# A change to a kernel

A Trainium2 kernel in Tile. Each change is traced through the code before it is run; then its result is given, and at the end why.

## The inputs

From the reference program:

~~~python
D_MODEL = 1024
BATCH = 1
SEQ = 512
DEPTH = 1
HEAD_DIM = 64
NSA_HEADS = 8
NSA_KV_GROUPS = 2
NSA_HPG = NSA_HEADS // NSA_KV_GROUPS
NSA_WIDTH = NSA_HEADS * HEAD_DIM
NSA_KV_WIDTH = NSA_KV_GROUPS * HEAD_DIM
CMP_LEN = 32
CMP_STRIDE = 16
CMP_HIDDEN = 2 * HEAD_DIM
SLC_BLOCK = 64
SLC_TOPN = 16
WINDOW = 512
MOBA_HEADS = 8
MOBA_WIDTH = MOBA_HEADS * HEAD_DIM
MOBA_BLOCK = 256
MOBA_TOPK = 3
TOTAL_HEADS = NSA_HEADS + MOBA_HEADS
Q_CHUNK = 32
RMS_EPS = 1e-6
COL_WIDTHS = (NSA_WIDTH, 6 * NSA_KV_WIDTH, 3 * NSA_HEADS, NSA_WIDTH, 3 * MOBA_WIDTH, MOBA_WIDTH, 2 * D_MODEL)
IN_COLS = NSA_WIDTH + 6 * NSA_KV_WIDTH + 3 * NSA_HEADS + NSA_WIDTH + 3 * MOBA_WIDTH + MOBA_WIDTH + 2 * D_MODEL
kernel_name = 'hybrid_nsa_moba_gated_block'
_drawn_inputs = setup_inputs
def setup_inputs(seed: int = 0) -> dict:
    key = jax.random.key(seed)
    ks = jax.random.split(key, 13)
    def nrm(k, shape, s):
        return jax.random.normal(k, shape, jnp.float32) * s
    return {
        'x': nrm(ks[0], (BATCH, SEQ, D_MODEL), 1.0),
        'norm_pre': 1.0 + nrm(ks[1], (DEPTH, D_MODEL), 0.1),
        'w_in': nrm(ks[2], (DEPTH, D_MODEL, IN_COLS), D_MODEL ** -0.5),
        'cmp_pe_k': nrm(ks[3], (DEPTH, CMP_LEN, HEAD_DIM), 0.1),
        'cmp_w1_k': nrm(ks[4], (DEPTH, CMP_LEN, HEAD_DIM, CMP_HIDDEN), (CMP_LEN * HEAD_DIM) ** -0.5),
        'cmp_w2_k': nrm(ks[5], (DEPTH, CMP_HIDDEN, HEAD_DIM), CMP_HIDDEN ** -0.5),
        'cmp_pe_v': nrm(ks[6], (DEPTH, CMP_LEN, HEAD_DIM), 0.1),
        'cmp_w1_v': nrm(ks[7], (DEPTH, CMP_LEN, HEAD_DIM, CMP_HIDDEN), (CMP_LEN * HEAD_DIM) ** -0.5),
        'cmp_w2_v': nrm(ks[8], (DEPTH, CMP_HIDDEN, HEAD_DIM), CMP_HIDDEN ** -0.5),
        'w_branch_a': nrm(ks[9], (DEPTH, NSA_WIDTH, D_MODEL), NSA_WIDTH ** -0.5),
        'w_branch_b': nrm(ks[10], (DEPTH, MOBA_WIDTH, D_MODEL), MOBA_WIDTH ** -0.5),
        'w_o': nrm(ks[11], (DEPTH, D_MODEL, D_MODEL), D_MODEL ** -0.5),
        'norm_post': 1.0 + nrm(ks[12], (DEPTH, D_MODEL), 0.1),
    }
def setup_inputs(seed=0):
    import zlib
    import numpy as np
    out = dict(_drawn_inputs(seed))
    spreads = {}
    factors = {'cmp_pe_k': 8.0}
    for name, (base, spread) in spreads.items():
        noise = np.random.default_rng([zlib.crc32(name.encode()), seed]).standard_normal(out[name].shape)
        drawn = base * np.exp(spread * noise) if base else spread * noise
        out[name] = __import__('jax').numpy.asarray(drawn.astype(out[name].dtype))
    for name, factor in factors.items():
        out[name] = (out[name] * factor).astype(out[name].dtype)
    return out
~~~

## The kernel

This version passes the check below.

~~~python
from contextlib import ExitStack
import numpy as np
import concourse.bass as bass
import concourse.tile as tile
from concourse import mybir
from concourse.masks import make_identity
from concourse._compat import with_exitstack
F32 = mybir.dt.float32
F32R = mybir.dt.float32r
AF = mybir.ActivationFunctionType
ALU = mybir.AluOpType
PSUM = bass.MemoryType.PSUM
T = 512
D = 1024
HD = 64
KT = D // 128
NT = T // 128
G, P = 2, 4
NB = 31
BIG = 1.0e30
EPS = 1e-6
C_QA, C_KC, C_KS, C_VS, C_KW, C_VW = 0, 512, 768, 896, 1024, 1152
C_ZA, C_QB, C_KB, C_VB, C_ZB, C_MG = 1304, 1816, 2328, 2840, 3352, 3864
SLOPES = [float(s) for s in (2.0 ** (-8.0 * np.arange(1, 17) / 16)).astype(np.float32)]
SL_A, SL_B = SLOPES[0::2], SLOPES[1::2]
PO = [None, 0, 256, 640]
TO = {0: 0, 3: 512, 1: 640, 2: 1024}
TQ0 = {0: 0, 1: 1, 2: 2, 3: 2}
@with_exitstack
def hybrid_block(ctx, tc, x, norm_pre, w_in, pe_k, w1_k, w2_k, pe_v, w1_v, w2_v,
                 w_a, w_b, w_o, norm_post, out):
    nc = tc.nc
    x, out = x[0], out[0]
    norm_pre, norm_post = norm_pre[0], norm_post[0]
    w_in, w_a, w_b, w_o = w_in[0], w_a[0], w_b[0], w_o[0]
    pe = {"k": pe_k[0], "v": pe_v[0]}
    w1 = {"k": w1_k[0], "v": w1_v[0]}
    w2 = {"k": w2_k[0], "v": w2_v[0]}
    act, dve, pool, pe_eng = nc.scalar, nc.vector, nc.gpsimd, nc.tensor
    def enter(**kw):
        return ctx.enter_context(tc.tile_pool(**kw))
    const = enter(name="const", bufs=1)
    wraw = enter(name="wraw", bufs=2)
    wspl = enter(name="wspl", bufs=3)
    psum = enter(name="psum", bufs=2, space=PSUM)
    s4 = enter(name="s4", bufs=12)
    zp = enter(name="zp", bufs=4)
    small = enter(name="small", bufs=2)
    def ps(tag, name):
        return psum.tile([128, 512], F32, tag=tag, bufs={"t": 3, "o": 1}.get(tag, 2), name=name)
    def s4tile(name):
        return s4.tile([128, 1024], F32R, tag="s4", name=name)
    mm = pe_eng.matmul
    def f(ap):
        return ap.bitcast(F32)
    def bc_row(v):
        return bass.AP(tensor=v.tensor, offset=v.offset, ap=[[0, 128], [1, D]])
    uh = const.tile([128, KT, T], F32R, name="uh")
    ul = const.tile([128, KT, T], F32R, name="ul")
    ident = const.tile([128, 128], F32, name="ident")
    warmup = s4.tile([128, 1024], F32R, tag="s4", name="warmup")
    dve.memset(f(warmup[:, 0:512]), 0.5)
    make_identity(nc, ident)
    neghalf = const.tile([128, 1], F32, name="neghalf")
    pool.memset(neghalf, -0.5)
    klos = [const.tile([128, 2, 2, T], F32R, name=f"klos{i}") for i in range(2)]
    rowsel = const.tile([128, 2], F32, name="rowsel")
    def cols(c0, n):
        return w_in[:, c0:c0 + n].rearrange("(k p) c -> p k c", p=128)
    class Chunk:
        def __init__(self, name, load, pieces, gen):
            self.name, self.load, self.pieces, self.gen = name, load, pieces, gen
            self.raw, self.slots, self.own = None, {}, False
        def do_load(self, raw=None):
            if self.raw is None:
                self.raw = raw or wraw.tile([128, 2048], F32, tag="raw", name="raw_" + self.name)
                self.load(self.raw)
        def split_pieces(self, s):
            def get():
                if s not in self.slots:
                    self.slots[s] = wspl.tile([128, 4096 // 2], F32R, tag="ws", name=f"ws_{self.name}_{s}")
                return self.slots[s]
            res = []
            for fn in self.pieces(s):
                def go(fn=fn):
                    src, hi, lo = fn(self.raw, get())
                    act.activation(hi, src, AF.Copy)
                    dve.tensor_tensor(lo, src, f(hi), op=ALU.subtract)
                res.append(go)
            return res
    def std_pieces(s):
        def piece(k0):
            def fn(raw, slot):
                r = raw.rearrange("p (k c) -> p k c", k=8)[:, k0:k0 + 2, s * 128:(s + 1) * 128]
                v = slot.rearrange("p (h k c) -> p h k c", h=2, k=8)
                return r, v[:, 0, k0:k0 + 2], v[:, 1, k0:k0 + 2]
            return fn
        return [piece(k) for k in range(0, 8, 2)]
    def half_pieces(n):
        kk = 1024 // n
        def pieces(s):
            def piece(k):
                def fn(raw, slot):
                    r = raw.rearrange("p (k c) -> p k c", c=n)[:, s * kk + k]
                    v = slot.rearrange("p (h k c) -> p h k c", h=2, c=n)
                    return r, v[:, 0, k], v[:, 1, k]
                return fn
            return [piece(k) for k in range(kk)]
        return pieces
    def pair_pieces(s):
        def piece(k0):
            def fn(raw, slot):
                r = raw.rearrange("p (k g c) -> p k g c", k=8, g=2)[:, k0:k0 + 2, :, s * 64:(s + 1) * 64]
                v = slot.rearrange("p (h k g c) -> p h k g c", h=2, k=8, g=2)
                return r, v[:, 0, k0:k0 + 2], v[:, 1, k0:k0 + 2]
            return fn
        return [piece(k) for k in range(0, 8, 2)]
    def w1_pieces(s):
        def piece(k0):
            def fn(raw, slot):
                r = raw.rearrange("p (l e) -> p l e", l=16)[:, 8 * s + k0:8 * s + k0 + 2]
                v = slot.rearrange("p (l h e) -> p l h e", l=8, h=2)
                return r, v[:, k0:k0 + 2, 0], v[:, k0:k0 + 2, 1]
            return fn
        return [piece(k) for k in range(0, 8, 2)]
    def proj(slot, dst, kts=range(KT), rh=None, rl=None):
        rh, rl = rh or (lambda k: uh[:, k]), rl or (lambda k: ul[:, k])
        v = slot.rearrange("p (h k c) -> p h k c", h=2, k=8)
        kts = list(kts)
        for n, k in enumerate(kts):
            mm(dst, v[:, 0, k], rh(n), start=(n == 0), stop=False)
            mm(dst, v[:, 0, k], rl(n), start=False, stop=False)
            mm(dst, v[:, 1, k], rh(n), start=False, stop=(n == len(kts) - 1))
            yield 0.65
    def std_gen(name, evac):
        def gen(ch):
            for s in range(2):
                pt = ps("mm", f"mm_{name}_{s}")
                yield from proj(ch.slots[s], pt)
                evac(s, pt)
                yield "slot"
        return gen
    def load_std(c0):
        def load(raw):
            nc.sync.dma_start(raw.rearrange("p (k c) -> p k c", k=8), cols(c0, 256))
        return load
    def load_two(c0, c1):
        def load(raw):
            r = raw.rearrange("p (k g c) -> p k g c", k=8, g=2)
            nc.sync.dma_start(r[:, :, 0], cols(c0, 128))
            nc.sync.dma_start(r[:, :, 1], cols(c1, 128))
        return load
    qs, kst, klo, vst, zs, zpair = {}, {}, {}, {}, {}, {}
    def evac_q(name):
        def evac(pt):
            t = s4tile("q_" + name)
            qs[name] = t
            v = t.rearrange("p (s q) -> p s q", s=2)
            act.activation(v[0:64, 0], pt[0:64], AF.Copy, scale=-0.125)
            act.activation(v[64:128, 1], pt[64:128], AF.Copy, scale=-0.125)
            dve.scalar_tensor_tensor(v[64:128, 0], pt[0:64], -0.125, f(v[0:64, 0]),
                                     op0=ALU.mult, op1=ALU.subtract)
            dve.scalar_tensor_tensor(v[0:64, 1], pt[64:128], -0.125, f(v[64:128, 1]),
                                     op0=ALU.mult, op1=ALU.subtract)
        return evac
    def evac_k(name):
        def evac(pt):
            t = s4tile("k_" + name)
            n = ("ks", "kw", "b0", "b1", "b2", "b3").index(name)
            l = klos[n // 2 % 2][:, n % 2]
            kst[name], klo[name] = t, l
            v = t.rearrange("p (s q) -> p s q", s=2)
            act.activation(v[0:64, 0], pt[0:64], AF.Copy)
            act.activation(v[64:128, 1], pt[64:128], AF.Copy)
            dve.tensor_tensor(l[0:64, 0], pt[0:64], f(v[0:64, 0]), op=ALU.subtract)
            dve.tensor_tensor(l[64:128, 1], pt[64:128], f(v[64:128, 1]), op=ALU.subtract)
            dve.tensor_copy(v[64:128, 0], v[0:64, 0])
            dve.tensor_copy(v[0:64, 1], v[64:128, 1])
        return evac
    def evac_z(idx):
        def evac(pt):
            sg = small.tile([128, T], F32, tag="ev", name=f"sg_{idx}")
            act.activation(sg, pt, AF.Tanh, scale=0.5)
            if idx % 2 == 0:
                zpair[0] = zp.tile([128, 1024], F32, tag="z", name=f"z_{idx}")
            z = zpair[0][:, (idx % 2) * 512:(idx % 2) * 512 + 512]
            zs[idx] = z
            dve.scalar_tensor_tensor(z, sg, 1.0, pt, op0=ALU.add, op1=ALU.mult)
        return evac
    def run(g):
        for _ in g:
            pass
    k2T = {}
    def evac_c(kv):
        def evac(pt):
            t = early.tile([128, 2, 256], F32, name="k2T_" + kv)
            k2T[kv] = t
            v = pt.rearrange("p (t r) -> p t r", r=2)
            act.activation(t[0:64, 0], v[0:64, :, 0], AF.Copy)
            dve.tensor_copy(t[64:128, 0], v[0:64, :, 1])
            act.activation(t[0:64, 1], v[64:128, :, 0], AF.Copy)
            dve.tensor_copy(t[64:128, 1], v[64:128, :, 1])
        return evac
    def w1_gen(kv):
        def gen(ch):
            pt = ps("o", "mm_w1_" + kv)
            for s in range(2):
                v = ch.slots[s].rearrange("p (l e) -> p l e", l=8)
                for l in range(8):
                    lp = 8 * s + l
                    mm(pt[:, 0:256], blk[kv][:, lp], v[:, l], start=(lp == 0), stop=(lp == 15))
                    yield 0.11
                yield "slot"
            compress_tail(kv, pt)
        return gen
    def load_w1(kv):
        def load(raw):
            nc.sync.dma_start(raw.rearrange("p (l e) -> p l e", l=16),
                              w1[kv].rearrange("(l r) d e -> (r d) l e", r=2))
        return load
    def vb_gen(c):
        def gen(ch):
            banks = [ps("mm", f"mm_vb{c}_{b}") for b in range(2)]
            for s in range(2):
                v = ch.slots[s].rearrange("p (h k c) -> p h k c", h=2, k=4)
                for tt in range(NT):
                    o = banks[tt // 2][:, (tt % 2) * 256:(tt % 2) * 256 + 256]
                    a = slice(tt * 128, tt * 128 + 128)
                    for k in range(4):
                        kk = 4 * s + k
                        first = s == 0 and k == 0 and tt % 2 == 0
                        last = s == 1 and k == 3 and tt % 2 == 1
                        mm(o, uh[:, kk, a], v[:, 0, k], start=first, stop=False, skip_group_check=True)
                        mm(o, uh[:, kk, a], v[:, 1, k], start=False, stop=False, skip_group_check=True)
                        mm(o, ul[:, kk, a], v[:, 0, k], start=False, stop=last, skip_group_check=True)
                        if k % 2 == 1:
                            yield 0.65
                    if s == 1 and tt % 2 == 1:
                        b = tt // 2
                        src = banks[b].rearrange("p (t h d) -> p t h d", t=2, h=4)
                        for hp in range(2):
                            key = f"b{2 * c + hp}"
                            if b == 0:
                                vst[key] = s4tile("v_" + key)
                            dst = vst[key].rearrange("p (t h w d) -> p t h w d", t=4, h=2, w=2)
                            for t2 in range(2):
                                hi = dst[:, 2 * b + t2, :, 0]
                                act.activation(hi, src[:, t2, 2 * hp:2 * hp + 2], AF.Copy)
                                dve.tensor_tensor(dst[:, 2 * b + t2, :, 1], src[:, t2, 2 * hp:2 * hp + 2],
                                                  f(hi), op=ALU.subtract)
                yield "slot"
        return gen
    def load_pair(c0, c):
        def load(raw):
            r = raw.rearrange("p (k g c) -> p k g c", k=8, g=2)
            for g in range(G):
                nc.sync.dma_start(r[:, :, g], cols(c0 + g * 256 + c * 128, 128))
        return load
    def two_evacs(a, b):
        return lambda s, pt: (a, b)[s](pt)
    mst, mparts, ysp, gtile = {}, {}, {}, {}
    def load_ab(c):
        def load(raw):
            r = raw.rearrange("p (k c) -> p k c", k=8)
            wa = w_a[:, c * 256:c * 256 + 256].rearrange("(g k d) c -> g d k c", g=2, k=4)
            for g in range(2):
                nc.sync.dma_start(r[g * 64:(g + 1) * 64, 0:4], wa[g])
            nc.sync.dma_start(r[:, 4:8], w_b[:, c * 256:c * 256 + 256].rearrange("(k p) c -> p k c", p=128))
        return load
    def gate_evac(which, c):
        def evac(s, pt):
            if s == 0:
                gtile[which] = s4.tile([128, 1024], F32, tag="s4", name=f"g{which}_{c}")
            g = gtile[which][:, s * 512:(s + 1) * 512]
            act.activation(g, pt, AF.Tanh, scale=0.5)
            mparts[which, 2 * c + s] = g
        return evac
    def ab_gen(c):
        def gen(ch):
            for s in range(2):
                m = 2 * c + s
                pa = ps("s", f"pa_{m}")
                yield from proj(ch.slots[s], pa, range(0, 4),
                                lambda n: ysp["a", n][:, 0:512], lambda n: ysp["a", n][:, 512:1024])
                pb = ps("t", f"pb_{m}")
                yield from proj(ch.slots[s], pb, range(4, 8),
                                lambda n: ysp["b", n][:, 0:512], lambda n: ysp["b", n][:, 512:1024])
                ga, gb = mparts["a", m], mparts["b", m]
                dve.scalar_tensor_tensor(ga, ga, 1.0, pa, op0=ALU.add, op1=ALU.mult)
                dve.scalar_tensor_tensor(gb, gb, 1.0, pb, op0=ALU.add, op1=ALU.mult)
                pool.tensor_tensor(ga, ga, gb, op=ALU.add)
                if m < 4:
                    t = zp.tile([128, 1024], F32R, tag="z", name=f"m_{m}")
                else:
                    t = (s4 if m < 6 else mp).tile([128, 1024], F32R, tag="s4" if m < 6 else f"m{m}", name=f"m_{m}")
                t = t.rearrange("p (h q) -> p h q", h=2)
                mst[m] = t
                act.activation(t[:, 0], ga, AF.Copy)
                dve.tensor_tensor(t[:, 1], ga, f(t[:, 0]), op=ALU.subtract)
                yield "slot"
        return gen
    def load_wo(n, h):
        def load(raw):
            nc.sync.dma_start(raw.rearrange("p (k c) -> p k c", k=4),
                              w_o[h * 512:(h + 1) * 512, n * 512:(n + 1) * 512]
                              .rearrange("(k p) c -> p k c", p=128))
        return load
    def sel(ch, a, b):
        return Chunk(ch, a, std_pieces, b)
    early_chunks = [
        sel("kcvc", load_std(C_KC), std_gen("kcvc", two_evacs(evac_c("k"), evac_c("v")))),
        sel("ksw", load_two(C_KS, C_KW), std_gen("ksw", two_evacs(evac_k("ks"), evac_k("kw")))),
    ]
    for c, kv in enumerate("kv"):
        early_chunks.append(Chunk("w1" + kv, load_w1(kv), w1_pieces, w1_gen(kv)))
        early_chunks[-1].own = True
        early_chunks.append(Chunk(f"qa{c}", load_pair(C_QA, c), pair_pieces,
                                  std_gen(f"qa{c}", two_evacs(evac_q(f"a{2 * c}"), evac_q(f"a{2 * c + 1}")))))
    za = [Chunk(f"za{c}", load_pair(C_ZA, c), pair_pieces,
                std_gen(f"za{c}", two_evacs(evac_z(2 * c), evac_z(2 * c + 1)))) for c in range(2)]
    zb = [sel(f"zb{c}", load_std(C_ZB + 256 * c),
              std_gen(f"zb{c}", two_evacs(evac_z(4 + 2 * c), evac_z(5 + 2 * c)))) for c in range(2)]
    vb = [Chunk(f"vb{c}", load_std(C_VB + 256 * c), half_pieces(256), vb_gen(c)) for c in range(2)]
    qkb = [sel(f"qkb{t}", load_two(C_QB + 128 * t, C_KB + 128 * t),
               std_gen(f"qkb{t}", two_evacs(evac_q(f"b{t}"), evac_k(f"b{t}")))) for t in range(4)]
    fill_chunks = [za[0], za[1], vb[0], vb[1], zb[0], qkb[0], zb[1], qkb[1], qkb[2], qkb[3]]
    ga = [sel(f"ga{c}", load_std(C_MG + 256 * c), std_gen(f"ga{c}", gate_evac("a", c))) for c in range(4)]
    gb = [sel(f"gb{c}", load_std(C_MG + D + 256 * c), std_gen(f"gb{c}", gate_evac("b", c))) for c in range(4)]
    ab = [sel(f"ab{c}", load_ab(c), ab_gen(c)) for c in range(4)]
    merge_chunks = [ga[0], gb[0], ga[1], gb[1], ab[0], ab[1], ga[2], gb[2], ab[2], ga[3], gb[3], ab[3]]
    wo0_banks = []
    wo1 = {}
    def wo0_gen(h):
        def gen(ch):
            for s in range(2):
                v = ch.slots[s].rearrange("p (h k c) -> p h k c", h=2, k=2)
                for k in range(2):
                    kk = 4 * h + 2 * s + k
                    for tt in range(NT):
                        if kk == 0:
                            wo0_banks.append(ps("st"[tt // 2], f"wo0_{tt}"))
                        a = slice(tt * 128, tt * 128 + 128)
                        o = wo0_banks[tt]
                        mm(o, mst[kk][:, 0, a], v[:, 0, k], start=(kk == 0), stop=False)
                        mm(o, mst[kk][:, 0, a], v[:, 1, k], start=False, stop=False)
                        mm(o, mst[kk][:, 1, a], v[:, 0, k], start=False, stop=(kk == KT - 1))
                        yield 0.65
                yield "slot"
        return gen
    def wo1_gen(h):
        def gen(ch):
            wo1[h] = (ch.slots[0], ch.slots[1])
            yield 0.0
        return gen
    end_chunks = [Chunk(f"wo0{h}", load_wo(0, h), half_pieces(512), wo0_gen(h)) for h in range(2)]
    stream = early_chunks + fill_chunks + merge_chunks + end_chunks
    pos = {c.name: i for i, c in enumerate(stream)}
    state = {"done": set(), "spent": 0.0}
    order = []
    for c in stream:
        order += [(c, 0), (c, 1)]
    for kv, q in (("k", "qa0"), ("v", "qa1")):
        i = 2 * pos["w1" + kv]
        order[i + 1], order[i + 2] = order[i + 2], order[i + 1]
    unsplit, later = {}, []
    def load_ahead():
        while len(unsplit) < 2:
            c = next((c for c, _ in order if c.raw is None and not c.own), None)
            if c is None:
                return
            c.do_load()
            unsplit[c.name] = 2
    def take_pieces(item):
        c, sl = item
        pieces = c.split_pieces(sl)
        def last(go=pieces[-1]):
            go()
            if c.own:
                return
            unsplit[c.name] -= 1
            if not unsplit[c.name]:
                del unsplit[c.name]
            load_ahead()
        return pieces[:-1] + [last]
    def stream_gen():
        gens = {}
        for n, (ch, sl) in enumerate(order):
            todo = take_pieces(order[n + 1]) if n + 1 < len(order) else []
            if n == 0:
                todo = []
            g = gens.setdefault(ch.name, ch.gen(ch))
            for y in g:
                if y == "slot":
                    break
                yield y
                if todo:
                    todo.pop(0)()
                for e in list(later):
                    e[0] -= 1
                    if e[0] == 0:
                        later.remove(e)
                        e[1]()
            for go in todo:
                go()
            if sl == 1:
                for y in g:
                    yield y
                state["done"].add(ch.name)
                yield 0.0
    sg = stream_gen()
    def fill(us):
        while us > 0 and ("gb1" not in state["done"]):
            try:
                c = next(sg)
                us -= c
                state["spent"] += c
            except StopIteration:
                return
    def drain_to(name):
        while name not in state["done"]:
            try:
                state["spent"] += next(sg)
            except StopIteration:
                return
    early_cm = tc.tile_pool(name="early", bufs=1)
    early = early_cm.__enter__()
    def rstd_of(ss, r, eps):
        dve.tensor_scalar(r, ss, 1.0 / D, eps, op0=ALU.mult, op1=ALU.add)
        pool.tensor_tensor(r, r, neghalf, op=ALU.pow)
    warm = const.tile([128, 1], F32, name="warm")
    act.activation(warm, neghalf, AF.Exp)
    xt = [early.tile([128, D], F32, name=f"x_{tt}") for tt in range(NT)]
    npre = early.tile([KT, 128], F32, name="npre")
    npreT = early.tile([128, KT], F32, name="npreT")
    ra = early.tile([128, KT, 280], F32, name="ra")
    wa_hl = early.tile([128, 2, KT, 280], F32R, name="wa_hl")
    gates = const.tile([128, NT, 24], F32, name="gates")
    def load_x(tt, parts=1):
        w = D // parts
        for c in range(0, D, w):
            nc.sync.dma_start(xt[tt][:, c:c + w], x[tt * 128:(tt + 1) * 128, c:c + w])
    def load_ra(h):
        k = slice(4 * h, 4 * h + 4)
        nc.sync.dma_start(ra[:, k, 0:128], cols(C_VS, 128)[:, k])
        nc.sync.dma_start(ra[:, k, 128:280], cols(C_VW, 152)[:, k])
    load_x(0, 2)
    nc.sync.dma_start(npre, norm_pre.rearrange("(k p) -> k p", k=KT))
    load_x(1)
    load_ra(0)
    load_ra(1)
    load_x(2)
    load_x(3)
    load_ahead()
    cvt = {}
    for kv in "kv":
        t = s4.tile([128, 1024], F32, tag="s4", name="cv_" + kv)
        cvt[kv] = t
        nc.sync.dma_start(t[0:16, 0:128], pe[kv].rearrange("(l r) d -> l (r d)", r=2))
        for i in range(2 if kv == "k" else 1):
            nc.sync.dma_start(t[:, 128 + 64 * i:192 + 64 * i], w2[kv])
    rs, up, sss = {}, {}, {}
    def x_stats(tt, parts=1):
        sq = s4.tile([128, D], F32, tag="s4", name=f"sq_{tt}")
        ss = early.tile([128, 2], F32, name=f"ss_{tt}")
        rs[tt] = early.tile([128, 1], F32, name=f"rs_{tt}")
        w = D // parts
        for n in range(parts):
            act.activation(sq[:, n * w:n * w + w], xt[tt][:, n * w:n * w + w], AF.Square, accum_out=ss[:, n:n + 1])
        sss[tt] = ss
        if parts == 2:
            r = rs[tt]
            dve.tensor_scalar(ss[:, 0:1], ss[:, 0:1], 1.0 / D, EPS, op0=ALU.mult, op1=ALU.add)
            dve.scalar_tensor_tensor(r, ss[:, 1:2], 1.0 / D, ss[:, 0:1], op0=ALU.mult, op1=ALU.add)
            pool.tensor_tensor(r, r, neghalf, op=ALU.pow)
    def x_stats_r(tt):
        rstd_of(sss[tt][:, 0:1], rs[tt], EPS)
    diag = {}
    def x_diag(tt):
        diag[tt] = early.tile([128, 128], F32, name=f"diag_{tt}")
        dve.tensor_scalar(diag[tt], ident, rs[tt], None, op0=ALU.mult)
    def x_scale(tt, h):
        c = slice(512 * h, 512 * h + 512)
        act.activation(xt[tt][:, c], xt[tt][:, c], AF.Copy, scale=rs[tt])
    def x_transpose(tt, h):
        pt = ps("t", f"ut_{tt}_{h}")
        for k in range(4):
            kk = 4 * h + k
            o, i = pt[:, k * 128:(k + 1) * 128], xt[tt][:, kk * 128:(kk + 1) * 128]
            if tt in diag:
                mm(o, i, diag[tt], start=True, stop=True)
            else:
                pe_eng.transpose(o, i, ident)
        up[tt, h] = pt
    def x_hi(tt, h):
        u = xt[tt][:, 512 * h:512 * h + 512].rearrange("p (k t) -> p k t", k=4)
        dve.tensor_tensor(u, up[tt, h].rearrange("p (k t) -> p k t", k=4),
                          npreT[:, 4 * h:4 * h + 4, None].to_broadcast([128, 4, 128]), op=ALU.mult)
        hi = uh[:, 4 * h:4 * h + 4, tt * 128:tt * 128 + 128]
        up[tt, h] = (u, hi)
        act.activation(hi, u, AF.Copy)
    def x_low(tt, h, eng=dve):
        u, hi = up[tt, h]
        eng.tensor_tensor(ul[:, 4 * h:4 * h + 4, tt * 128:tt * 128 + 128], u, f(hi), op=ALU.subtract)
    def wa_hi(k, eng=None):
        if eng is not None:
            eng.tensor_copy(wa_hl[:, 0, k:k + 2], ra[:, k:k + 2])
            return
        act.activation(wa_hl[:, 0, k:k + 2], ra[:, k:k + 2], AF.Copy)
    def wa_lo(k, eng=dve):
        eng.tensor_tensor(wa_hl[:, 1, k:k + 2], ra[:, k:k + 2], f(wa_hl[:, 0, k:k + 2]), op=ALU.subtract)
    vst["slc"], vst["win"] = s4tile("v_slc"), s4tile("v_win")
    apt = {}
    def a_mm(tt, parts, last=2, ks=range(KT)):
        a = slice(tt * 128, tt * 128 + 128)
        if tt not in apt:
            apt[tt] = ps("s", f"pa_{tt}")
        pt = apt[tt]
        for n in parts:
            u, h = ((uh, 0), (ul, 0), (uh, 1))[n]
            for k in ks:
                mm(pt[:, 0:280], u[:, k, a], wa_hl[:, h, k], start=(n == 0 and k == 0),
                   stop=(n == last and k == KT - 1))
    def a_views(tt):
        for n, key in enumerate(("slc", "win")):
            dst = vst[key].rearrange("p (t h w d) -> p t h w d", t=4, h=2, w=2)
            yield apt[tt][:, n * 128:(n + 1) * 128].rearrange("p (h d) -> p h d", h=2), dst[:, tt, :, 0], dst[:, tt, :, 1]
    def a_evac_act(tt):
        for src, hi, lo in a_views(tt):
            act.activation(hi, src, AF.Copy)
        act.activation(gates[:, tt], apt[tt][:, 256:280], AF.Tanh, scale=0.5)
        pool.tensor_scalar(gates[:, tt], gates[:, tt], 0.5, 0.5, op0=ALU.mult, op1=ALU.add)
    def a_evac_dve(tt):
        for src, hi, lo in a_views(tt):
            dve.tensor_tensor(lo, src, f(hi), op=ALU.subtract)
    first = [p for sl in range(2) for p in take_pieces(order[sl])]
    both = (0, 1)
    wt = ps("mm", "warmup")
    def keep_warm(n):
        for _ in range(n):
            mm(wt, warmup[:, 0:128], warmup[:, 0:512], start=True, stop=True)
    with tc.manual_schedule():
        keep_warm(13)
        x_stats(0, 2)
        pt = ps("t", "npreT_ps")
        pe_eng.transpose(pt[:, 0:KT], npre, ident[0:KT, 0:KT])
        x_stats(1)
        x_diag(0)
        x_transpose(0, 0)
        x_stats_r(1)
        dve.tensor_copy(npreT, pt[:, 0:KT])
        wa_hi(0)
        x_transpose(0, 1)
        x_diag(1)
        x_transpose(1, 0)
        wa_hi(2)
        x_hi(0, 0)
        wa_hi(4, pool)
        wa_hi(6)
        wa_lo(4, pool)
        x_transpose(1, 1)
        x_hi(0, 1)
        x_stats(2)
        a_mm(0, (0,))
        x_hi(1, 0)
        x_low(0, 0)
        x_low(0, 1)
        x_hi(1, 1)
        x_stats_r(2)
        a_mm(0, (1,))
        wa_lo(0)
        x_stats(3)
        a_mm(1, (0,))
        a_mm(0, (2,), 2, (4, 5, 0, 1))
        x_scale(2, 0)
        x_scale(2, 1)
        wa_lo(2)
        x_stats_r(3)
        a_mm(1, (2,), 2, (4, 5, 0, 1))
        x_transpose(2, 0)
        wa_lo(6)
        x_scale(3, 1)
        a_mm(0, (2,), 2, (2, 3, 6, 7))
        x_low(1, 1, pool)
        x_low(1, 0)
        x_scale(3, 0)
        x_transpose(2, 1)
        x_hi(2, 0)
        a_evac_act(0)
        a_mm(1, (2,), 1, (2, 3, 6, 7))
        x_transpose(3, 1)
        x_hi(2, 1)
        x_low(2, 0)
        x_low(2, 1, pool)
        x_transpose(3, 0)
        a_evac_dve(0)
        a_mm(1, (1,), 1)
        x_hi(3, 0)
        x_hi(3, 1)
        a_evac_act(1)
        a_mm(2, (0,))
        x_low(3, 0)
        a_mm(2, (2,), 1)
        a_mm(2, (1,), 1)
        a_evac_dve(1)
        x_low(3, 1)
        first[0]()
        a_evac_act(2)
        first[1]()
        first[2]()
        first[3]()
        first[4]()
        first[5]()
        a_mm(3, (0, 1, 2))
        first[6]()
        a_evac_act(3)
        a_evac_dve(3)
        a_evac_dve(2)
        first[7]()
    early_cm.__exit__(None, None, None)
    early_cm = tc.tile_pool(name="early2", bufs=1)
    early = early_cm.__enter__()
    for c in early_chunks:
        if c.own:
            c.do_load(early.tile([128, 2048], F32, name="raw_" + c.name))
    kcsl = s4tile("kcsl")
    kcs = kcsl[:, 0:448].rearrange("p (g c) -> p g c", g=2)
    kcl = kcsl[:, 448:896].rearrange("p (g c) -> p g c", g=2)
    pool.memset(f(kcs), 0.0)
    pool.memset(f(kcl), 0.0)
    vcs = const.tile([128, 2, 2, 128], F32R, name="vcs")
    pool.memset(rowsel, 0.0)
    for i in range(4):
        pool.memset(rowsel[32 * i:32 * i + 32, i % 2:i % 2 + 1], 1.0)
    for t in klos:
        for n in range(2):
            pool.memset(f(t[64:128, n, 0]), 0.0)
            pool.memset(f(t[0:64, n, 1]), 0.0)
    blk, pe2, w2t = {}, {}, {}
    for kv in "kv":
        t = cvt[kv]
        w2t[kv] = t[:, 128:256].rearrange("p (a b) -> p a b", a=2)
        pt = ps("t", "ps_pe_" + kv)
        pe_eng.transpose(pt[:, 0:16], t[0:16, 0:128], ident[0:16, 0:16])
        pe2[kv] = t[:, 256:272]
        dve.tensor_copy(pe2[kv], pt[:, 0:16])
    def build_blocks(kv):
        b = early.tile([128, 16, 62], F32, tag="blk", bufs=2, name="blk_" + kv)
        s = early.tile([128, 16, 2, 64], F32R, name="blks_" + kv)
        pool.memset(f(s[:, :, :, 62:64]), 0.0)
        src = k2T[kv].rearrange("p g (n l) -> p l g n", l=8)
        for h in range(2):
            o = b[:, 8 * h:8 * h + 8].rearrange("p l (g n) -> p l g n", g=2)
            dve.tensor_tensor(o, src[:, :, :, h:h + NB],
                              pe2[kv][:, 8 * h:8 * h + 8, None, None].to_broadcast([128, 8, 2, NB]), op=ALU.add)
        act.activation(s[:, :, 0, 0:62], b, AF.Copy)
        dve.tensor_tensor(s[:, :, 1, 0:62], b, f(s[:, :, 0, 0:62]), op=ALU.subtract)
        blk[kv] = s.rearrange("p l h n -> p l (h n)")
    def compress_tail(kv, pt):
        t = s4.tile([128, 1024], F32, tag="s4", name="h_" + kv)
        hq, h0, h1, ht = t[0:62, 0:256], t[0:62, 256:384], t[0:62, 384:512], t[:, 512:768]
        act.activation(hq, pt[64:126, 0:256], AF.Copy)
        dve.tensor_tensor(hq, pt[0:62, 0:256], hq, op=ALU.add)
        dve.tensor_tensor(h0, hq[:, 0:128], hq[:, 128:256], op=ALU.add)
        act.activation(h1, h0, AF.Tanh, scale=0.5)
        dve.scalar_tensor_tensor(h0, h1, 1.0, h0, op0=ALU.add, op1=ALU.mult)
        if kv == "v":
            hr = ht.rearrange("p (g r n) -> p g r n", g=2, r=4)
            pool.memset(hr[:, :, :, NB:32], 0.0)
        def second():
            ph = ps("t", "ph_" + kv)
            pe_eng.transpose(ph[:, 0:62], h0, ident[0:62, 0:62])
            src = ph[:, 0:62].rearrange("p (g n) -> p g n", g=2)
            if kv == "k":
                dve.tensor_scalar(ht[:, 0:62], ph[:, 0:62], 0.5, None, op0=ALU.mult)
            else:
                for r4 in range(4):
                    dve.tensor_scalar(hr[:, :, r4, 0:NB], src, 0.5, None, op0=ALU.mult)
        def third():
            pk = ps("t", "pk_" + kv)
            if kv == "k":
                mm(pk[:, 0:62], w2t["k"].rearrange("p a b -> p (a b)"), ht[:, 0:62], start=True, stop=True)
                src = pk[:, 0:62].rearrange("p (g n) -> p g n", g=2)
                act.activation(kcs[:, :, 96:96 + NB], src, AF.Copy)
                dve.tensor_tensor(kcl[:, :, 96:96 + NB], src, f(kcs[:, :, 96:96 + NB]), op=ALU.subtract)
            else:
                for g in range(G):
                    mm(pk[:, g * 64:(g + 1) * 64], ht[:, g * 128:(g + 1) * 128], w2t["v"][:, 0],
                       start=True, stop=True)
                src = pk[:, 0:128].rearrange("p (g d) -> p g d", g=2)
                for i in range(2):
                    act.activation(vcs[:, i, :, 0:64], src, AF.Copy, scale=rowsel[:, i:i + 1])
                    dve.scalar_tensor_tensor(vcs[:, i, :, 64:128], src, rowsel[:, i:i + 1], f(vcs[:, i, :, 0:64]),
                                             op0=ALU.mult, op1=ALU.subtract)
        later.append([6, second])
        later.append([10, third])
    drain_to("kcvc")
    build_blocks("k")
    build_blocks("v")
    drain_to("w1v")
    early_cm.__exit__(None, None, None)
    att_cm = tc.tile_pool(name="att", bufs=1)
    att = att_cm.__enter__()
    dbase = att.tile([128, T], F32, name="dbase")
    pool.iota(dbase, pattern=[[-1, T]], base=384, channel_multiplier=1, allow_small_or_imprecise_dtypes=True)
    pool.affine_select(out=dbase, in_=dbase, pattern=[[-1, T]], compare_op=ALU.is_ge, fill=BIG,
                       base=384, channel_multiplier=1)
    distc = att.tile([128, NT, 32], F32, name="distc")
    pool.iota(distc, pattern=[[128, NT], [-16, 32]], base=-31, channel_multiplier=1,
              allow_small_or_imprecise_dtypes=True)
    pool.affine_select(out=distc, in_=distc, pattern=[[128, NT], [-16, 32]], compare_op=ALU.is_ge, fill=BIG,
                       base=-31, channel_multiplier=1)
    pool.memset(distc[:, :, NB:32], BIG)
    pts = [att.tile([128, 21 * 128], F32R, name=f"pt{i}") for i in range(2)]
    for t in pts:
        pool.memset(f(t[:, 0:128]), 0.0)
    drain_to("qa1")
    pcs, csc = {}, {}
    def cmp_scores(g):
        sp = ps("s", f"sc_{g}")
        for p in range(P):
            q = qs[f"a{p}"][:, g * 512:g * 512 + 512]
            w = slice(96 - 32 * p, 224 - 32 * p)
            mm(sp, kcs[:, g, w], q, start=(p == 0), stop=False)
            mm(sp, kcl[:, g, w], q, start=False, stop=(p == P - 1))
        both = s4.tile([128, 1024], F32, tag="s4", name=f"sc_{g}")
        bias, sc = both[:, 0:512], both[:, 512:1024]
        b = bias.rearrange("p (i h n) -> p i h n", i=4, h=4)
        for p in range(P):
            pool.tensor_scalar(b[:, :, p], distc, SL_A[4 * g + p], None, op0=ALU.mult)
        act.activation(sc, sp, AF.Copy)
        csc[g] = both
    def cmp_probs(g):
        both = csc[g]
        bias, sc = both[:, 0:512], both[:, 512:1024]
        s3 = sc.rearrange("p (a n) -> p a n", n=32)
        tp = ps("t", f"scT_{g}")
        for i in range(NT):
            pe_eng.transpose(tp[:, i * 128:(i + 1) * 128], sc[:, i * 128:(i + 1) * 128], ident)
        dve.tensor_tensor(sc, tp, bias, op=ALU.add)
        st = small.tile([128, 2, 16], F32, tag="cst", name=f"cst_{g}")
        dve.tensor_reduce(st[:, 0], s3, axis=mybir.AxisListType.X, op=ALU.min)
        dve.tensor_scalar(st[:, 0], st[:, 0], 1e20, None, op0=ALU.min)
        dve.tensor_tensor(s3, s3, st[:, 0, :, None].to_broadcast([128, 16, 32]), op=ALU.subtract)
        act.activation(sc, sc, AF.Exp, scale=-1.0)
        dve.tensor_reduce(st[:, 1], s3, axis=mybir.AxisListType.X, op=ALU.add)
        dve.tensor_scalar(st[:, 1], st[:, 1], 1e-30, None, op0=ALU.max)
        dve.reciprocal(st[:, 1], st[:, 1])
        dve.tensor_tensor(st[:, 1].rearrange("p (i h) -> p i h", i=4), st[:, 1].rearrange("p (i h) -> p i h", i=4),
                          gates[:, :, 4 * g:4 * g + 4], op=ALU.mult)
        dve.tensor_tensor(s3, s3, st[:, 1, :, None].to_broadcast([128, 16, 32]), op=ALU.mult)
        csc[g] = sc
    def cmp_transpose(g):
        sc = csc[g]
        tp = ps("t", f"tc_{g}")
        for i in range(NT):
            pe_eng.transpose(tp[:, i * 128:(i + 1) * 128], sc[:, i * 128:(i + 1) * 128], ident)
        for i in range(2):
            t = att.tile([128, T], F32R, name=f"pc_{g}_{i}")
            mine, other = slice(64 * i, 64 * i + 64), slice(64 - 64 * i, 128 - 64 * i)
            act.activation(t[mine], tp[mine], AF.Copy)
            dve.tensor_tensor(t[other], tp[mine], f(t[mine]), op=ALU.subtract)
            pcs[g, i] = t
    biases = {}
    def bias_of(key, slope):
        if key not in biases:
            t = att.tile([128, T], F32, tag="bias", bufs=2, name=f"bias_{key}")
            pool.tensor_scalar(t, dbase, slope, None, op0=ALU.mult)
            biases.clear()
            biases[key] = t
        return biases[key]
    pst, pbig, p0 = {}, {}, {}
    def p_start(u):
        p0[u] = att.tile([128, 128], F32, tag="p0", bufs=3, name=f"p0_{u}")
        pst[u] = small.tile([128, 2, 4], F32, tag="st", bufs=4, name=f"st_{u}")
    def p_of(u, i):
        return p0[u] if i == 0 else pbig[u][:, PO[i]:PO[i] + 128 * (i + 1)]
    kpair = att.tile([128, 2, 2, 128], F32R, name="kpair")
    for w, key in enumerate(("ks", "kw")):
        act.activation(kpair[:, :, w], kst[key].rearrange("p (s q) -> p s q", s=2)[:, :, 0:128], AF.Copy)
    def qk_part(u, tiles):
        un = units[u]
        if NT - 1 in tiles:
            if u not in pst:
                p_start(u)
            pbig[u] = att.tile([128, 1152], F32, tag="p", bufs=2, name=f"p_{u}")
        bias = bias_of(un["bias"], un["slope"])
        h = un["half"]
        for i in tiles:
            if i == 0 and un["k"] == "kw":
                continue
            sp = ps("s", f"s_{u}_{i}")
            n = 128 * (i + 1)
            nn = max(n, 256)
            q = qs[un["q"]][:, h * 512 + i * 128:h * 512 + i * 128 + 128]
            if i == 0 and un["k"] == "ks":
                p_start(u + 1)
                hi, lo = kpair[:, h], klos[0][:, :, h, 0:128]
                todo = [(u, sp[:, 0:128]), (u + 1, sp[:, 128:256])]
            else:
                hi, lo = kst[un["k"]][:, h * 512:h * 512 + nn], klo[un["k"]][:, h, 0:nn]
                todo = [(u, sp[:, 0:n])]
            mm(sp[:, 0:nn], q, hi, start=True, stop=False)
            mm(sp[:, 0:nn], q, lo, start=False, stop=True)
            for v, src in todo:
                pp, st = p_of(v, i), pst[v]
                dve.tensor_tensor_reduce(pp, src, bias[:, 384 - 128 * i:512], 1.0, 3.0e38, ALU.add, ALU.min,
                                         st[:, 0, i:i + 1])
                act.activation(pp, pp, AF.Exp, bias=st[:, 0, i:i + 1], scale=-1.0, accum_out=st[:, 1, i:i + 1])
    def norm_part(u):
        un = units[u]
        st = pst[u]
        r = st[:, 1]
        dve.tensor_scalar(r, r, 1e-30, None, op0=ALU.max)
        dve.reciprocal(r, r)
        if un["gate"] is not None:
            dve.tensor_tensor(r, r, gates[:, :, un["gate"]], op=ALU.mult)
        for i in range(NT - 1, -1, -1):
            pp = p_of(u, i)
            (dve if i >= 2 else pool).tensor_scalar(pp, pp, st[:, 1, i:i + 1], None, op0=ALU.mult)
    def pt_hl(u):
        return pts[u % 2][:, 128:128 + 1280], pts[u % 2][:, 128 + 1280:128 + 2560]
    def pt_of(u, part, j):
        if j == 3:
            b = 1 + 10 * part + TO[3] // 128
            return pts[u % 2].rearrange("p (b c) -> p b c", c=128)[:, 0:b + 1:b]
        n = 512 - 128 * TQ0[j]
        return pt_hl(u)[part][:, TO[j]:TO[j] + n]
    def t_part(u, bank):
        h, l = pt_hl(u)
        tp = ps("t", f"t_{u}_{bank}")
        blocks = ([(0, i) for i in range(4)], [(3, 3), (1, 1), (1, 2), (1, 3)], [(2, 2), (2, 3)])[bank]
        c0 = 512 * bank
        n = 128 * len(blocks)
        for b, (j, i) in enumerate(blocks):
            pe_eng.transpose(tp[:, b * 128:(b + 1) * 128], p_of(u, i)[:, 128 * j:128 * j + 128], ident)
        act.activation(h[:, c0:c0 + n], tp[:, 0:n], AF.Copy)
        dve.tensor_tensor(l[:, c0:c0 + n], tp[:, 0:n], f(h[:, c0:c0 + n]), op=ALU.subtract)
    ostate = {}
    def pv_part(u):
        un = units[u]
        first, last = un["first"], un["last"]
        if first:
            ostate["o"] = ps("o", f"o_{u}")
        o = ostate["o"]
        vn, vh = un["v"]
        v = vst[vn].rearrange("p (t h w) -> p t h w", t=4, h=2)
        for j in range(NT):
            q0 = TQ0[j]
            mm(o[:, q0 * 128:512], v[:, j, vh], pt_of(u, 0, j), start=(first and j == 0), stop=False)
            mm(o[:, q0 * 128:512], v[:, j, vh], pt_of(u, 1, j), start=False,
               stop=(last and j == 3 and un["cmp"] is None))
        if last and un["cmp"] is not None:
            g, p = un["cmp"]
            mm(o, vcs[:, p % 2, g], pcs[g, p // 2], start=False, stop=True)
        if last:
            zt, half = un["z"]
            mine, other = slice(64 * half, 64 * half + 64), slice(64 - 64 * half, 128 - 64 * half)
            t = small.tile([128, T], F32, tag="ev", name=f"ot_{u}")
            act.activation(t[mine], o[other], AF.Copy, scale=0.5)
            dve.scalar_tensor_tensor(t[mine], o[mine], 0.5, t[mine], op0=ALU.mult, op1=ALU.add)
            pool.tensor_tensor(zs[zt][mine], t[mine], zs[zt][mine], op=ALU.mult)
            if half == 1 and zt >= 4:
                split_y(zt - 4)
                split_y(zt)
    def split_y(zt):
        br, n = ("a", zt) if zt < 4 else ("b", zt - 4)
        y = s4tile(f"ys_{br}{n}")
        ysp[br, n] = y
        act.activation(y[:, 0:512], zs[zt], AF.Copy)
        dve.tensor_tensor(y[:, 512:1024], zs[zt], f(y[:, 0:512]), op=ALU.subtract)
    units = []
    for p in range(P):
        for g in range(G):
            for b, kk in ((1, "s"), (2, "w")):
                units.append(dict(q=f"a{p}", half=g, k="k" + kk, v=({"s": "slc", "w": "win"}[kk], g),
                                  slope=SL_A[4 * g + p], bias=f"a{g}{p}", gate=8 * b + 4 * g + p,
                                  cmp=(g, p), first=b == 1, last=b == 2, z=(p, g)))
    NA = len(units)
    for hb in range(8):
        t, h = divmod(hb, 2)
        units.append(dict(q=f"b{t}", half=h, k=f"b{t}", v=(f"b{t}", h), slope=SL_B[hb], bias=f"b{hb}",
                          gate=None, cmp=None, first=True, last=True, z=(4 + t, h)))
    NU = len(units)
    state["spent"] = 0.0
    cmp_scores(0)
    fill(1.4)
    cmp_probs(0)
    def need(u):
        if u >= NA and (u - NA) % 2 == 0:
            drain_to(f"qkb{(u - NA) // 2}")
    total = sum(10.4 for c in stream[pos["za0"]:pos["gb1"] + 1])
    with tc.manual_schedule(engines={mybir.EngineType.PE}):
        for s in range(NU + 2):
            f3 = max(0.0, total - state["spent"]) / (NU + 2 - s) / 3
            if s < NU:
                need(s)
                qk_part(s, (3, 2))
            fill(f3)
            if s < NU:
                qk_part(s, (1, 0))
                norm_part(s)
            if s == 1:
                cmp_scores(1)
            if s in (2, 3):
                cmp_transpose(s - 2)
            if s == 1:
                fill(f3 / 2)
                cmp_probs(1)
                fill(f3 / 2)
            else:
                fill(f3)
            if 0 <= s - 2:
                pv_part(s - 2)
            if 0 <= s - 1 < NU:
                for bank in range(3):
                    t_part(s - 1, bank)
            fill(f3)
    att_cm.__exit__(None, None, None)
    mp = enter(name="mp", bufs=1)
    npost = mp.tile([128, D], F32, name="npost")
    nc.scalar.dma_start(npost, bc_row(norm_post))
    wo1h = mp.tile([128, 2, KT, 512], F32R, name="wo1h")
    run(sg)
    for h in range(2):
        raw = wraw.tile([128, 2048], F32, tag="raw", name=f"raw_wo1{h}")
        load_wo(1, h)(raw)
        r = raw.rearrange("p (k c) -> p k c", k=4)
        for k in range(4):
            act.activation(wo1h[:, 0, 4 * h + k], r[:, k], AF.Copy)
            dve.tensor_tensor(wo1h[:, 1, 4 * h + k], r[:, k], f(wo1h[:, 0, 4 * h + k]), op=ALU.subtract)
    for tt in range(NT):
        a = slice(tt * 128, tt * 128 + 128)
        two = wraw.tile([128, 2048], F32, tag="raw", name=f"xr_{tt}")
        xr = two[:, 0:D]
        nc.sync.dma_start(xr, x[a])
        ss = small.tile([128, 8], F32, tag="ss", name=f"sso_{tt}")
        r = ss[:, 7:8]
        last = tt == NT - 1
        cuts = [(0, 512), (512, 768), (768, 1024)] if last else [(0, 512), (512, 1024)]
        part = None
        for n, (c0, c1) in enumerate(cuts):
            if n == 0:
                o = wo0_banks[tt]
            else:
                o = ps(("mm", "o")[(tt + n + 1) % 2], f"wo1_{tt}_{n}")[:, 0:c1 - c0]
                w = slice(c0 - 512, c1 - 512)
                for k in range(KT):
                    mm(o, mst[k][:, 0, a], wo1h[:, 0, k, w], start=(k == 0), stop=False)
                    mm(o, mst[k][:, 0, a], wo1h[:, 1, k, w], start=False, stop=False)
                    mm(o, mst[k][:, 1, a], wo1h[:, 0, k, w], start=False, stop=(k == KT - 1))
            sq = small.tile([128, T], F32, tag="ev", name=f"sqo_{tt}_{n}")
            act.activation(sq[:, 0:c1 - c0], o, AF.Square, accum_out=ss[:, n:n + 1])
            to = r if n == len(cuts) - 1 else ss[:, 3 + n:4 + n]
            if n == 0:
                dve.tensor_scalar(to, ss[:, 0:1], 1.0 / D, 4.0 * EPS, op0=ALU.mult, op1=ALU.add)
            else:
                dve.scalar_tensor_tensor(to, ss[:, n:n + 1], 1.0 / D, part, op0=ALU.mult, op1=ALU.add)
            part = to
            if n == len(cuts) - 1:
                pool.tensor_tensor(r, r, neghalf, op=ALU.pow)
            dve.tensor_tensor(two[:, D + c0:D + c1], o, npost[:, c0:c1], op=ALU.mult)
        for c0, c1 in cuts:
            dve.scalar_tensor_tensor(xr[:, c0:c1], two[:, D + c0:D + c1], r, xr[:, c0:c1],
                                     op0=ALU.mult, op1=ALU.add)
            nc.sync.dma_start(out[a, c0:c1], xr[:, c0:c1])
_INS = ['x', 'norm_pre', 'w_in', 'cmp_pe_k', 'cmp_w1_k', 'cmp_w2_k', 'cmp_pe_v', 'cmp_w1_v', 'cmp_w2_v',
        'w_branch_a', 'w_branch_b', 'w_o', 'norm_post']
_OUTS = [((1, 512, 1024), 'float32')]
def kernel(**inputs):
    import numpy as _np
    import concourse.bacc as _bacc
    import concourse.tile as _tile
    from concourse import mybir as _mybir
    from concourse.bass_utils import run_bass_kernel_spmd as _run
    nc = _bacc.Bacc("TRN2", target_bir_lowering=False, num_devices=1)
    arrays, args = {}, []
    for name in _INS:
        a = _np.ascontiguousarray(inputs[name])
        arrays[f"in_{name}_dram"] = a
        args.append(nc.dram_tensor(f"in_{name}_dram", a.shape, _mybir.dt.from_np(a.dtype), kind="ExternalInput").ap())
    for i, (shape, dtype) in enumerate(_OUTS):
        dt = _mybir.dt.from_np(_np.dtype(dtype))
        args.append(nc.dram_tensor(f"out_{i}_dram", shape, dt, kind="ExternalOutput").ap())
    with _tile.TileContext(nc) as tc:
        hybrid_block(tc, *args)
    r = _run(nc, [arrays], core_ids=[0])
    got = tuple(r.results[0][f"out_{i}_dram"] for i in range(len(_OUTS)))
    return got[0]
~~~

## The check

Each version is built for the chip and then run in the instruction-level simulator with its race detector on. The run must end, and the outputs must be finite and agree with the reference within bounds. A version can fail by a data race, a semaphore race, a deadlock, NaN or inf, wrong values, a read of memory that it has not written, or a refusal by the build. The simulator fills memory that was never written with NaN and refuses most reads of bytes that still belong to an earlier tile. Tile gives a tile its slot at its first write; tiles of one tag take their slots in the order in which the code first writes them, while other ready work may be reordered; a deadlock over slots is found when the kernel is built.

## Change 1, to the kernel above

~~~diff
--- before.py
+++ after.py
@@ -323,7 +323,7 @@
     vb = [Chunk(f"vb{c}", load_std(C_VB + 256 * c), half_pieces(256), vb_gen(c)) for c in range(2)]
     qkb = [sel(f"qkb{t}", load_two(C_QB + 128 * t, C_KB + 128 * t),
                std_gen(f"qkb{t}", two_evacs(evac_q(f"b{t}"), evac_k(f"b{t}")))) for t in range(4)]
-    fill_chunks = [za[0], za[1], vb[0], vb[1], zb[0], qkb[0], zb[1], qkb[1], qkb[2], qkb[3]]
+    fill_chunks = [za[0], za[1], vb[0], zb[0], qkb[0], zb[1], qkb[1], vb[1], qkb[2], qkb[3]]
     ga = [sel(f"ga{c}", load_std(C_MG + 256 * c), std_gen(f"ga{c}", gate_evac("a", c))) for c in range(4)]
     gb = [sel(f"gb{c}", load_std(C_MG + D + 256 * c), std_gen(f"gb{c}", gate_evac("b", c))) for c in range(4)]
     ab = [sel(f"ab{c}", load_ab(c), ab_gen(c)) for c in range(4)]
~~~

### Trace

1. The diff has one hunk. In `fill_chunks`, `vb[1]` moves from index 3 to index 7, behind `zb[0], qkb[0], zb[1], qkb[1]`. It touches the order of first writes in tag "s4" (12 slots: `v_b2`, `v_b3`), tag "mm" (PSUM, 2 slots), tags "ws" and "raw", and the PE order. No shape or index changes.

2. Could a unit read `vst["b2"]` before it exists? Its first reader is `pv_part(20)` at s=22. `need(20)` drains `qkb2` at s=20, and `vb1` is ahead of it in the stream. The names `q_b0` to `k_b1` only come earlier. The `need` order closes this.

3. Do the z tiles change? Tag "z" has 4 slots for z_0, z_2, z_4 and z_6, in the same order as before. `pos["gb1"]` keeps its index, so `total` stays 14 × 10.4 = 145.6.

4. Next is the pace of the filler. Each chunk yields 16 times at 0.65. `fill(1.4)` takes 3 yields. At s=0, f3 = 143.65/26/3 = 1.84, so each of three fills takes 3 yields and the step takes 9. Step 1 splits one fill into two halves of 0.92, 2 yields each, for 10. At s=13, f3 = 66.95/13/3 = 1.72, still 3 yields. The cumulative count after step s is 9s+13 for s≥1: 121 after s=12, 130 after s=13, 139 after s=14.

5. Position of `vb1` now: index 7, yields 113 to 128. Both banks come from `banks = [ps("mm", ...) for b in range(2)]`, which holds both "mm" slots. The bank 0 evacuation, emitted when yield 125 is requested, writes `v_b2` and `v_b3` (`for hp in range(2)`). Bank 1's evacuation writes the same two tiles. `qkb2`'s first matmul is emitted for yield 129, in the last fill of s=13, and needs an "mm" slot.

6. Are "s4" slots available for both? Holders at that point of s=13:
- `v_slc` and `v_win`, read by `pv_part` until u=15, at s=17.
- `k_ks`, read through `qk_part(14)`, and `k_kw`, read through `qk_part(15)`.
- `q_a3`, read by units 12 to 15. `q_a0`, `q_a1` and `q_a2` ended at s=3, 7 and 11.
- `v_b0`, `v_b1`, `q_b0`, `k_b0`, `q_b1`, `k_b1`, all first read for units 16 and up.

That is 5 + 6 = 11. `kcsl`, `sc_0`, `sc_1`, `cv_*` and `h_*` ended earlier. `v_b2` takes slot 12, and `v_b3` is the 13th.

7. Can something free a slot before PE needs it? The earliest release is `k_ks`, after the last parts of `qk_part(14, (1, 0))`. Those matmuls are written after yield 129, and even after the first fill of s=14 (yields 131 to 133). The loop runs in `tc.manual_schedule(engines={mybir.EngineType.PE})`, so PE keeps the written order. The Trainium skill's TensorE page also says MATMULs start and complete in program order; only LDWEIGHTS are pulled ahead.

8. Can ACT or DVE reorder around it? Neither `vb1` bank is free until its `v_b3` part is copied, because bank 0 and bank 1 both hold hp=1 columns. So `qkb2`'s first matmul waits on the copies, the copies wait on an s4 slot, the slot waits on `qk_part(14)`, and that stands behind the matmul on PE. The cycle is closed. Moving the copies cannot break it.

9. Does the same count wrongly condemn the old order? There the 13th tile is `k_b1`, evacuated after yield 128, and it holds one "mm" slot only. `mm_qkb2_0` takes the slot that `q_b1`'s evacuation freed. The next "mm" tile is wanted at yield 137, in the last fill of s=14, after `qk_part(14, (1, 0))` has released `k_ks`. `k_b1` can then be written. The following tile at yield 145 falls in the second fill of s=15, after all of unit 15's scores, when `k_kw` and `q_a3` are released. The old order fits the 12 slots, so the count agrees with the passing code.

10. How much margin does the cycle have? Yield 129 would have to slip past 133 to follow `qk_part(14, (1, 0))`. The fixed yield costs make the count exact, so a slip of five is not in the code.

11. Data races and wrong values: Tile orders the accesses, and the arithmetic is only moved. Nothing else precedes the slot cycle.

12. Forecast: the build is expected to find a deadlock over tag "s4" and tag "mm" at `mm_qkb2_0`, independent of the schedule of ACT and DVE.

Verdict before the run: it deadlocks (chance of passing: 5 in 100).

### Result

The version deadlocked.

~~~text
DeadlockException: Deadlock detected!
Tile bias_b1_2840 (needed by I-2841, InstTensorScalarPtr from kernel.py::767) is waiting for a slot of tag 'bias' of pool 'att' (bufs=2); all of that tag's slots are held by bias_a13_2524, bias_b0_2735.
Tile v_b3_2442 (needed by I-2443, InstActivation from kernel.py::248) is waiting for a slot of tag 's4' of pool 's4' (bufs=12); all of that tag's slots are held by k_b0_1886, k_b1_2263, k_ks_550, k_kw_591, q_a3_870, q_b0_1779, q_b1_2165, v_b0_1453, v_b1_1458, v_b2_2437, v_slc_126, v_win_127.
Tile raw_gb0_2749 (needed by I-2750, InstDMACopy from kernel.py::145) is waiting for a slot of tag 'raw' of pool 'wraw' (bufs=2); all of that tag's slots are held by raw_ga0_2548, raw_qkb3_2326.
Tile mm_qkb2_0_2511 (needed by I-2512, InstMatmult from kernel.py::131) is waiting for a slot of tag 'mm' of pool 'psum' (bufs=2); all of that tag's slots are held by mm_vb1_0_2270, mm_vb1_1_2271.
Tile ws_qkb3_1_2716 (needed by I-2717, InstActivation from kernel.py::87) is waiting for a slot of tag 'ws' of pool 'wspl' (bufs=3); all of that tag's slots are held by ws_qkb2_0_2398, ws_qkb2_1_2515, ws_qkb3_0_2620.
If the tiles on a line above must be live at the same time, raise bufs= for their tag or give some of them another tag.
  line 984, in kernel: with _tile.TileContext(nc) as tc:
~~~

## Trying a fix

Steps 6 to 8 already found this fault: `v_b3` is the thirteenth "s4" tile, the twelve listed holders match, and `mm_qkb2_0` waits on `mm_vb1_0` and `mm_vb1_1`. A repair must place both `vb1` evacuations before `q_b1` and `k_b1` fill the tag.

~~~diff
--- before.py
+++ after.py
@@ -324,5 +324,5 @@
     qkb = [sel(f"qkb{t}", load_two(C_QB + 128 * t, C_KB + 128 * t),
                std_gen(f"qkb{t}", two_evacs(evac_q(f"b{t}"), evac_k(f"b{t}")))) for t in range(4)]
-    fill_chunks = [za[0], za[1], vb[0], zb[0], qkb[0], zb[1], qkb[1], vb[1], qkb[2], qkb[3]]
+    fill_chunks = [za[0], za[1], vb[0], zb[0], qkb[0], zb[1], vb[1], qkb[1], qkb[2], qkb[3]]
     ga = [sel(f"ga{c}", load_std(C_MG + 256 * c), std_gen(f"ga{c}", gate_evac("a", c))) for c in range(4)]
     gb = [sel(f"gb{c}", load_std(C_MG + D + 256 * c), std_gen(f"gb{c}", gate_evac("b", c))) for c in range(4)]
~~~

`vb1` now covers yields 97 to 112, still behind `zb0`, `qkb0` and `zb1`. Even with `q_a2` live, ten "s4" tiles are held, so `v_b2` and `v_b3` take slots eleven and twelve. From yield 113 the order equals the passing kernel's: `k_b1` is thirteenth and holds only one "mm" slot. Earlier, "s4" demand never exceeds the passing order's. No space is added. The remaining risk is an uncounted wait in the reordered early chunks, which looks small. Chance of passing: 94 in 100.

The patched version passed the check.

The run confirms that `vb[1]` one place earlier builds, meets no other slot deadlock and gives right values; the patched version was not run on a chip. The patch cures the fault for the check. It gives up only the place behind `qkb[1]` and keeps `vb[1]` behind `zb[0]`, `qkb[0]` and `zb[1]`. "A repair must place" is too strong: the fault needs one more slot, so a 13th "s4" buffer is another place to mend, but no run tested it or its space.

## Why change 1 failed

A tile gets its slot at its first write, and `tc.manual_schedule(engines={mybir.EngineType.PE})` keeps the matmuls as written. So a filler matmul may not wait, through an evacuation, on a slot that only later-written matmuls release. The rule comes from the check's account of slots and from that line. Before the change, the tile over the limit came from a chunk that left the other "mm" bank free. The "raw", "ws" and "bias" lines are likely consequences.

On a chip. The build stops while the instructions are being ordered, so no program exists and nothing reaches a chip.

The trace in hindsight. The forecast and its cause were right. Steps 5 to 8 hold and decided it, and the arithmetic recounts: 121 yields after s=12, 130 after s=13, f3 = 66.95/39, about 1.72. Step 9's account of the old order, with yields 137 and 145, also recounts; from yield 113 the patched version runs in that same order and passes. The trace did not mention the "bias", "raw" and "ws" waits.

To carry over. When filler chunks are reordered on an engine kept in written order, list the live tiles of each shared tag at every tile over `bufs`, and check whether its producer pins every PSUM slot that the next filler matmul needs before the releasing matmuls are issued.
